# A change to a kernel

A Trainium2 kernel in Tile. Each change is traced through the code before it is run; then its result is given, and at the end why.

## The inputs

From the reference program:

~~~python
D_MODEL = 1024
BATCH = 1
SEQ = 2048
DEPTH = 1
MEM_LEN = 256
HEAD_DIM = 64
CHUNK = 128
A_GROUPS = 4
A_WIDTH = D_MODEL // 2
A_GROUP_W = A_WIDTH // A_GROUPS
SWA_HEADS = 4
SWA_KV_HEADS = 2
SWA_WIDTH = SWA_HEADS * HEAD_DIM
SWA_KV_WIDTH = SWA_KV_HEADS * HEAD_DIM
WINDOW = 128
MEM_HEADS = 4
MEM_WIDTH = MEM_HEADS * HEAD_DIM
MIX_WIDTH = A_WIDTH + SWA_WIDTH + MEM_WIDTH
IN_WIDTH = 2 * A_WIDTH + SWA_WIDTH + 2 * SWA_KV_WIDTH + MEM_WIDTH + MIX_WIDTH
N_BUCKETS = 32
MAX_DISTANCE = 128
EPS = 1e-6
NEG = -1e30
kernel_name = "hymba_gmlp_swa_sink_memxattn_layer"
_drawn_inputs = setup_inputs
def setup_inputs(seed: int = 0) -> dict:
    key = jax.random.key(seed)
    ks = jax.random.split(key, 16)
    f32 = jnp.float32
    x = jax.random.normal(ks[0], (BATCH, SEQ, D_MODEL), f32)
    mem = jax.random.normal(ks[1], (BATCH, MEM_LEN, D_MODEL), f32)
    pre_norm_g = 1.0 + 0.05 * jax.random.normal(ks[2], (DEPTH, D_MODEL), f32)
    post_norm_g = 1.0 + 0.05 * jax.random.normal(ks[3], (DEPTH, D_MODEL), f32)
    mem_norm_g = 1.0 + 0.05 * jax.random.normal(ks[4], (DEPTH, D_MODEL), f32)
    w_in = jax.random.normal(ks[5], (DEPTH, D_MODEL, IN_WIDTH), f32) * D_MODEL ** -0.5
    w_mem_kv = jax.random.normal(ks[6], (DEPTH, D_MODEL, 2 * MEM_WIDTH), f32) * D_MODEL ** -0.5
    v_norm_g = 1.0 + 0.05 * jax.random.normal(ks[7], (DEPTH, A_WIDTH), f32)
    v_norm_b = 0.02 * jax.random.normal(ks[8], (DEPTH, A_WIDTH), f32)
    w_spatial = jax.random.normal(ks[9], (DEPTH, A_GROUPS, CHUNK, CHUNK), f32) * CHUNK ** -0.5
    b_spatial = 1.0 + 0.1 * jax.random.normal(ks[10], (DEPTH, A_GROUPS, CHUNK), f32)
    attn_sinks = 0.5 * jax.random.normal(ks[11], (DEPTH, SWA_HEADS), f32)
    rel_bias = 0.5 * jax.random.normal(ks[12], (N_BUCKETS, SWA_HEADS), f32)
    w_out = jax.random.normal(ks[13], (DEPTH, MIX_WIDTH, D_MODEL), f32) * MIX_WIDTH ** -0.5
    return {"x": x, "mem": mem, "pre_norm_g": pre_norm_g, "post_norm_g": post_norm_g,
            "mem_norm_g": mem_norm_g, "w_in": w_in, "w_mem_kv": w_mem_kv,
            "v_norm_g": v_norm_g, "v_norm_b": v_norm_b, "w_spatial": w_spatial,
            "b_spatial": b_spatial, "attn_sinks": attn_sinks, "rel_bias": rel_bias,
            "w_out": w_out}
def setup_inputs(seed=0):
    import zlib
    import numpy as np
    out = dict(_drawn_inputs(seed))
    spreads = {}
    factors = {'mem_norm_g': 8.0,
     'v_norm_g': 16.544,
     'v_norm_b': 42.891,
     'attn_sinks': 64.0,
     'b_spatial': 5.411,
     'rel_bias': 8.0}
    for name, (base, spread) in spreads.items():
        noise = np.random.default_rng([zlib.crc32(name.encode()), seed]).standard_normal(out[name].shape)
        drawn = base * np.exp(spread * noise) if base else spread * noise
        out[name] = __import__('jax').numpy.asarray(drawn.astype(out[name].dtype))
    for name, factor in factors.items():
        out[name] = (out[name] * factor).astype(out[name].dtype)
    return out
~~~

## The kernel

This version passes the check below. Parts that the changes do not touch are left out, as marked.

~~~python
import math
from contextlib import ExitStack, contextmanager
import concourse.bass as bass
import concourse.tile as tile
from concourse import mybir
from concourse.masks import make_identity
from concourse._compat import with_exitstack
F32 = mybir.dt.float32
F32R = mybir.dt.float32r
AF = mybir.ActivationFunctionType
ALU = mybir.AluOpType
AX = mybir.AxisListType
P = 128
D = 1024
KC = D // P
SEQ = 2048
TS = 512
NT = SEQ // TS
MEM = 256
EPS = 1e-6
NEG = -1e30
GELU_A = 0.044715
GELU_C = math.sqrt(2.0 / math.pi)
SCRATCH = 1024
SCALE = 64 ** -0.5
U_V, U_SV, U_K, U_Q, U_MQ, U_Z, U_U, U_O, U_MK, U_MV = 0, 4, 5, 6, 8, 10, 18, 22, 30, 32
N_UNITS = 34
W_OPS = ("B11", "B21", "B22", "T1", "T2", "T3", "T4")
STORE_AFTER = 6
TURN_SLOT = 30
A_SLOTS0, A_SLOTS = (14, 5, 8, 13, 35, 8, 11), (7, 5, 8, 13, 27, 7, 11)
@with_exitstack
def kernel_body(
    ctx: ExitStack,
# ... lines 35 to 48 left out
):
    nc = tc.nc
    PSUM = bass.MemoryType.PSUM
    hp = ctx.enter_context(tc.tile_pool(name="hp", bufs=1))
    wp = ctx.enter_context(tc.tile_pool(name="wp", bufs=4))
    phase = ctx.enter_context(ExitStack())
    cp = phase.enter_context(tc.tile_pool(name="cp", bufs=1))
    sp = phase.enter_context(tc.tile_pool(name="sp", bufs=2))
    tiny = phase.enter_context(tc.tile_pool(name="tiny", bufs=2))
    ps_mm = ctx.enter_context(tc.tile_pool(name="ps_mm", bufs=4, space=PSUM))
    ps_t = ctx.enter_context(tc.tile_pool(name="ps_t", bufs=4, space=PSUM))
    dram = ctx.enter_context(tc.tile_pool(name="dram", bufs=1, space=bass.MemoryType.DRAM))
    ctx.enter_context(tc.manual_schedule(engines={mybir.EngineType.PE, mybir.EngineType.SP}))
    def f32(ap):
        return ap.bitcast(F32)
    def split(hi, lo, src, lo_engine=None):
        nc.scalar.copy(hi, src)
        (lo_engine or nc.vector).tensor_tensor(lo, src, f32(hi), ALU.subtract)
    order = []
    for t in range(NT):
        order += [(U_V + j, t) for j in range(4)] + [(U_SV, t), (U_K, t), (U_Q, t), (U_Q + 1, t)]
        order += [(U_MQ, t), (U_MQ + 1, t), (U_Z + 4, t), (U_Z + 5, t)]
        if t == 0:
            order += [(U_MK, t), (U_MK + 1, t), (U_MV, t), (U_MV + 1, t)]
        order += [(U_U, t), (U_Z, t), (U_U + 1, t), (U_Z + 1, t), (U_Z + 6, t), (U_Z + 7, t),
                  (U_U + 2, t), (U_Z + 2, t), (U_U + 3, t), (U_Z + 3, t)]
    order += [("T2", 0), ("T2", 1), ("T3", 0), ("T3", 1)]
    ready = {}
    split_d = dram.tile([U_O, P, 2, D], F32, name="split_d")
    stored_at = {u: 1 if u < U_SV else NT if u < U_MQ else 0 for u in range(U_O)}
    wo_d = {op: dram.tile([2, P, 2, D], F32, name=f"wo_{op}") for op in W_OPS}
    yd = dram.tile([NT, KC, P, TS], F32, name="yd")
    sums_d = {n: dram.tile([4, P, TS], F32, name=f"sd_{n}") for n in ("S1", "S4")}
    made, stores = set(), []
    def raw_tile(name, shape=(P, D)):
        return wp.tile(list(shape), F32, tag="wraw", name=name, bufs=3)
    def load_unit(i):
        u, t = order[i]
        if u in wo_d or t > stored_at.get(u, 0):
            return
        raws[i] = raw_tile(f"wraw_{t}_{u}")
        for c in (slice(0, 512), slice(512, D)) if i == 0 else (slice(0, D),):
            nc.sync.dma_start(raws[i][:, c], wst[u][:, c])
            yield
    def split_unit(i):
        u, t = order[i]
        w = wp.tile([P, 2, D], F32R, tag="whl", name=f"whl_{t}_{u}")
        ready[u, t] = w
        if i not in raws:
            nc.sync.dma_start(f32(w), wo_d[u][t] if u in wo_d else split_d[u])
            return
        raw = raws.pop(i)
        for c in (slice(0, 512), slice(512, D)) if i == 0 else (slice(0, D),):
            split(w[:, 0, c], w[:, 1, c], raw[:, c], nc.vector if (i % 3 == 2 and i > 14) or i == 0 else nc.gpsimd)
        if stored_at.get(u) == t:
            stores.append((i, u, w))
    raws, loaded, halved = {}, [0], [0]
    def weight_unit(u, t):
        i = order.index((u, t))
        while halved[0] < min(i + 4, len(order)):
            if loaded[0] == halved[0]:
                list(load_unit(loaded[0]))
                loaded[0] += 1
            split_unit(halved[0])
            halved[0] += 1
        while loaded[0] < min(i + 5, len(order)):
            list(load_unit(loaded[0]))
            loaded[0] += 1
        while stores and stores[0][0] <= i:
            _, v, w = stores.pop(0)
            nc.sync.dma_start(split_d[v], f32(w))
        return ready.pop((u, t))
    def rms_rstd(ss, n, eps, name, tag=""):
        c = ss.shape[-1]
        a = tiny.tile([P, c], F32, tag=f"rs_a{c}", name=f"rsa_{name}")
        nc.vector.tensor_scalar(a, ss, 1.0 / n, eps, ALU.mult, ALU.add)
        r = tiny.tile([P, c], F32, tag=f"rs_r{c}{tag}", name=f"rsr_{name}")
        nc.gpsimd.tensor_tensor(r, a, mhalf[:, :c], ALU.pow)
        return r
    hTs = [hp.tile([P, 2, KC, TS], F32R, name=f"hT{i}") for i in range(2)]
    ident = cp.tile([P, P], F32, name="ident")
    make_identity(nc, ident)
    turn = cp.tile([P, P], F32, name="turn")
    nc.gpsimd.memset(turn, 0.0)
    nc.gpsimd.affine_select(turn, turn, [[1, P]], ALU.not_equal, 1.0, base=1 - P, channel_multiplier=1)
    mhalf = tiny.tile([P, 4], F32, tag="mhalf", name="mhalf", bufs=1)
    nc.vector.memset(mhalf, -0.5)
    colt = tiny.tile([P, 24], F32, tag="colt", name="colt", bufs=1)
    nc.scalar.dma_start(colt, cols)
    rel_t = tiny.tile([33, 4], F32, tag="rel_t", name="rel_t", bufs=1)
    hot_t = sp.tile([33, 383], F32, tag="xk", name="hot_t", bufs=2)
    nc.scalar.dma_start(rel_t, rel)
    nc.scalar.dma_start(hot_t, hot)
    warm = ps_t.tile([P, P], F32, tag="t", name="warm")
    for _ in range(8):
        nc.tensor.matmul(warm, ident, ident, start=True, stop=True)
    g_pre, g_mem = colt[:, 0:8], colt[:, 8:16]
    def token_stats(t):
        ss = tiny.tile([P, 4], F32, tag="ss", name=f"ss_{t}")
        for i in range(4):
            if t > 0:
                xs = raw_tile(f"xs_{t}_{i}")
            elif i % 2 == 0:
                xp = sp.tile([P, 2, D], F32, tag="vhat", name=f"xp_{i}", bufs=1)
            if t == 0:
                xs = xp[:, i % 2, :]
            r0 = t * TS + i * P
            nc.sync.dma_start(xs, x[r0 : r0 + P, :])
            nc.scalar.activation(xs, xs, AF.Square, accum_out=ss[:, i : i + 1])
            if i < 3:
                yield
        yield rms_rstd(ss, D, EPS, f"x{t}", "x")
    def along(rstd, t):
        bc = ps_t.tile([P, TS], F32, tag="t", name=f"bc_{t}")
        for i in range(4):
            nc.tensor.matmul(bc[:, i * P : (i + 1) * P], rstd[:, i : i + 1].broadcast_to([P, P]),
                             ident, start=True, stop=True)
        bcs = sp.tile([P, TS], F32, tag="bcs", name=f"bcs_{t}", bufs=2)
        nc.vector.tensor_copy(bcs, bc)
        return bcs
    def split_h(xk, t, k, bcs):
        hT = hTs[t % 2]
        g = g_pre[:, k : k + 1]
        if bcs is None:
            nc.scalar.mul(hT[:, 0, k, :], xk, g)
            nc.vector.scalar_tensor_tensor(hT[:, 1, k, :], xk, g, f32(hT[:, 0, k, :]), ALU.mult, ALU.subtract)
        else:
            nc.vector.scalar_tensor_tensor(xk, xk, g, bcs, ALU.mult, ALU.mult)
            split(hT[:, 0, k, :], hT[:, 1, k, :], xk)
    def load_h(t, k, bcs):
        xk = sp.tile([P, TS], F32, tag="xk", name=f"xk_{t}_{k}", bufs=2)
        nc.sync.dma_start(xk, xT[t, k])
        split_h(xk, t, k, bcs)
    late = {}
    def group(w, t, tag, pool=None, slot=None, scaled=True):
        ps = (pool or ps_mm).tile([P, TS], F32, tag="t" if pool else "mm", name=f"g_{tag}")
        n = 0
        hT = hTs[t % 2]
        for k in range(KC):
            for wi, hi in ((0, 0), (0, 1), (1, 0)):
                nc.tensor.matmul(ps, w[:, wi, k * P : (k + 1) * P], hT[:, hi, k, :],
                                 start=(n == 0), stop=(n == 3 * KC - 1))
                n += 1
            if slot and k % 2 and k < KC - 1:
                slot(k // 2)
        if t == 0 and scaled:
            sc = sp.tile([P, TS], F32, tag="a", name=f"sc_{tag}", bufs=3)
            nc.vector.tensor_tensor(sc, ps, late["bcs"], ALU.mult)
            ps = sc
        return ps
    wsp = cp.tile([P, 4, P], F32, name="wsp")
    bsp_t = sp.tile([P, 512], F32, tag="xk", name="bsp_t", bufs=2)
    sink_bc = tiny.tile([P, 4], F32, tag="sink_bc", name="sink_bc", bufs=1)
    ones = cp.tile([P, P], F32, name="ones")
    addend = cp.tile([P, 4, P], F32, name="addend")
    g_v = tiny.tile([P, 4], F32, tag="g_v", name="g_v", bufs=1)
    bias = cp.tile([P, 4, 256], F32, name="bias")
    vec_d = dram.tile([4, 383], F32, name="vec_d")
    def load_constants():
        nc.sync.dma_start(wsp, wspT)
        nc.sync.dma_start(bsp_t, bsp.broadcast_to([P, 512]))
        nc.sync.dma_start(sink_bc, sinks.broadcast_to([P, 4]))
        nc.vector.memset(ones, 1.0)
        nc.vector.tensor_scalar(g_v, colt[:, 16:20], 0.25, None, ALU.mult)
        nc.gpsimd.affine_select(wsp, wsp, [[0, 4], [1, P]], ALU.is_ge, 0.0, base=0, channel_multiplier=-1)
    def bias_constants():
        ad = ps_t.tile([P, 4, P], F32, tag="t", name="ad")
        nc.tensor.matmul(ad, ones, wsp, start=True, stop=True)
        for g in range(4):
            nc.vector.scalar_tensor_tensor(addend[:, g, :], ad[:, g, :], colt[:, 20 + g : 21 + g],
                                           bsp_t[:, g * P : (g + 1) * P], ALU.mult, ALU.add)
        nc.vector.tensor_scalar(addend, addend, 0.25, None, ALU.mult)
    def bias_vector():
        bv = ps_t.tile([4, 383], F32, tag="t", name="bv")
        nc.tensor.matmul(bv, rel_t, hot_t, start=True, stop=True)
        bvs = sp.tile([4, 383], F32, tag="e", name="bvs", bufs=3)
        nc.scalar.copy(bvs, bv)
        nc.scalar.dma_start(vec_d, bvs)
    def bias_rows():
        src = bass.AP(tensor=vec_d.tensor, offset=vec_d.offset, ap=[[1, P], [383, 4], [1, 256]])
        late["rows"] = sp.tile([P, 4, 256], F32, tag="O", name="bias_rows", bufs=1)
        nc.sync.dma_start(late["rows"], src)
    def bias_turned():
        for i in range(2):
            hs = slice(2 * i, 2 * i + 2)
            bt = ps_t.tile([P, 2, 256], F32, tag="t", name=f"bt_{i}")
            nc.tensor.matmul(bt, turn, late["rows"][:, hs, :], start=True, stop=True)
            nc.scalar.copy(bias[:, hs, :], bt)
    MK = cp.tile([P, 4, 2, MEM], F32R, name="MK")
    MV = cp.tile([P, 2, 4, 2, 64], F32R, name="MV")
    def prep_memory():
        mts = []
        for i in range(2):
            mts.append(sp.tile([P, 4, MEM], F32, tag=f"S{2 + i}", name=f"mt_{i}", bufs=1))
            nc.sync.dma_start(mts[i], memT[:, 4 * i : 4 * i + 4, :])
        ssm = tiny.tile([P, 2], F32, tag="ssm", name="ssm", bufs=1)
# ... lines 245 to 257 left out
    def memory_along():
        bc = ps_t.tile([P, MEM], F32, tag="t", name="bc_mem")
        for i in range(2):
            nc.tensor.matmul(bc[:, i * P : (i + 1) * P], late["rstd_mem"][:, i : i + 1].broadcast_to([P, P]),
                             ident, start=True, stop=True)
        late["bcs_mem"] = sp.tile([P, MEM], F32, tag="oh", name="bcs_mem", bufs=1)
        nc.scalar.mul(late["bcs_mem"], bc, SCALE)
    def project_memory(mT, slot):
        for u in range(4):
            w = weight_unit((U_MK if u < 2 else U_MV) + u % 2, 0)
            ps = ps_mm.tile([P, MEM], F32, tag="mm", name=f"gm_{u}")
# ... lines 269 to 278 left out
            if u < 2:
                mks = sp.tile([P, MEM], F32, tag="e", name=f"mks_{u}", bufs=3)
# ... lines 281 to 286 left out
            else:
                mvs = sp.tile([P, MEM], F32, tag="e", name=f"mvs_{u}", bufs=3)
                nc.scalar.copy(mvs, ps)
                late[u] = mvs
    def turn_values(u):
        tp = ps_mm.tile([P, 2, 2, 64], F32, tag="mm", name=f"mvt_{u}")
        for i in range(2):
            nc.tensor.transpose(tp[:, i].rearrange("p a b -> p (a b)"), late[u][:, i * P : (i + 1) * P], ident)
        hs = slice(2 * (u - 2), 2 * (u - 2) + 2)
        for i in range(2):
            r, hi = late["rstd_mem"][:, i : i + 1], MV[:, i, hs, 0, :]
            nc.scalar.mul(hi, tp[:, i], r)
            nc.vector.scalar_tensor_tensor(MV[:, i, hs, 1, :], tp[:, i], r, f32(hi), ALU.mult, ALU.subtract)
    KK = cp.tile([P, 2, 2, P + TS], F32R, name="KK")
    SV = cp.tile([P, 5, 2, 2, 64], F32R, name="SV")
    def split_heads(ps, tag, shape_tag):
        S = sp.tile([P, 2, TS], F32R, tag=shape_tag, name=f"S_{tag}", bufs=1)
        for e in range(2):
            src = ps[64 * e : 64 * e + 64, :]
            nc.scalar.copy(S[0:64, e, :], src)
            nc.vector.tensor_tensor(S[64:128, e, :], src, f32(S[0:64, e, :]), ALU.subtract)
        return S
    def window_unit(t, c, S, O, done):
        tag = f"b{t}_{c}"
        first = t == 0 and c == 0
        scale = late["rstd_q"][:, c : c + 1] if t == 0 else SCALE
        Lc = sp.tile([P, 4, P + 4], F32, tag="L", name=f"Lc_{tag}", bufs=4)
        nm = tiny.tile([P, 4], F32, tag="nm4", name=f"nm_{tag}")
        den = tiny.tile([P, 4], F32, tag="den4", name=f"den_{tag}")
        nc.vector.tensor_copy(Lc[:, :, P], sink_bc)
        for kv in range(2):
            hs = slice(2 * kv, 2 * kv + 2)
            lg = ps_t.tile([P, 2, 256], F32, tag="t", name=f"l_{tag}_{kv}")
# ... lines 320 to 326 left out
            L = sp.tile([P, 2, 256], F32, tag="L", name=f"L_{tag}_{kv}", bufs=4)
# ... lines 328 to 336 left out
        tp = ps_t.tile([P, 4, P], F32, tag="t", name=f"tp_{tag}")
        for h in range(4):
            nc.tensor.transpose(tp[:, h, :], Lc[:, h, :P], ident)
        own = sp.tile([P, 2, 4, P], F32R, tag="pT", name=f"po_{tag}")
        split(own[:, 0], own[:, 1], tp)
        if not first:
            prev = sp.tile([P, 2, 4, P], F32R, tag="pT", name=f"pp_{tag}")
# ... lines 344 to 349 left out
        o = ps_t.tile([P, 2, 256], F32, tag="t", name=f"o_{tag}")
# ... lines 351 to 356 left out
        oh = sp.tile([64, 2, 256], F32, tag="oh", name=f"oh_{tag}", bufs=1)
# ... lines 358 to 362 left out
    def memory_unit(t, h, cc, S, O, done):
        tag = f"c{t}_{h}_{cc}"
        lg = ps_t.tile([P, 2, 256], F32, tag="t", name=f"l_{tag}")
# ... lines 366 to 370 left out
        p = sp.tile([P, 2, 256], F32, tag="L", name=f"L_{tag}", bufs=4)
        nm = tiny.tile([P, 2], F32, tag="nm", name=f"nm_{tag}", bufs=4)
        den = tiny.tile([P, 2], F32, tag="den", name=f"den_{tag}", bufs=4)
# ... lines 374 to 383 left out
        tp = ps_t.tile([P, 2, 256], F32, tag="t", name=f"tp_{tag}")
# ... lines 385 to 387 left out
        pT = sp.tile([P, 2, 2, 256], F32R, tag="pT", name=f"pT_{tag}")
        split(pT[:, 0], pT[:, 1], tp)
        yield
        o = ps_t.tile([P, 256], F32, tag="t", name=f"o_{tag}")
        for n, (s, j) in enumerate(((0, 0), (0, 1), (1, 0), (1, 1))):
            nc.tensor.matmul(o, MV[:, j, h].rearrange("p a b -> p (a b)"), pT[:, s, j, :], start=(n == 0), stop=(n == 3))
        oh = sp.tile([64, 256], F32, tag="oh", name=f"oh_{tag}", bufs=1)
        nc.scalar.copy(oh, o[64:128, :])
        r0 = 64 * (h % 2)
        nc.vector.tensor_tensor(O()[r0 : r0 + 64, h // 2, 2 * cc * P : 2 * (cc + 1) * P], o[0:64, :], oh, ALU.add)
        done()
    def gelu2(ps, tag, out_tag, bufs):
        e = sp.tile([P, TS], F32, tag="e", name=f"e_{tag}", bufs=3)
        nc.scalar.activation(e, ps, AF.Square, scale=math.sqrt(GELU_A))
        nc.vector.scalar_tensor_tensor(e, e, 1.0, ps, ALU.add, ALU.mult)
        nc.scalar.activation(e, e, AF.Tanh, scale=GELU_C)
        G = sp.tile([P, TS], F32, tag=out_tag, name=f"G_{tag}", bufs=bufs)
        nc.vector.scalar_tensor_tensor(G, e, 1.0, ps, ALU.add, ALU.mult)
        return G
    def silu2(ps, tag, out_tag, bufs):
        G = sp.tile([P, TS], F32, tag=out_tag, name=f"Z_{tag}", bufs=bufs)
        nc.scalar.activation(G, ps, AF.Tanh, scale=0.5)
        nc.vector.scalar_tensor_tensor(G, G, 1.0, ps, ALU.add, ALU.mult)
        return G
    tick, stores_due = [0], []
    def store_later(dst, src, slots=STORE_AFTER):
        stores_due.append((tick[0] + slots, dst, src))
    def flush_stores(everything=False):
        for s in [s for s in stores_due if everything or s[0] <= tick[0]]:
            stores_due.remove(s)
            nc.sync.dma_start(s[1], s[2])
    def minus(out, a, b):
        nc.vector.tensor_tensor(out, a, b, ALU.subtract)
    @contextmanager
    def behind():
        now = tc.cur_priority
        tc.cur_priority = now + 2000
        yield
        tc.cur_priority = now
    def weight_operands(j, place):
        r, n = {}, {}
        def load(block):
            r[block] = raw_tile(f"wo_{block}_{j}")
            nc.sync.dma_start(r[block], wst[U_O + {"11": 0, "21": 2, "12": 4, "22": 6}[block] + j])
        def operand(op, raw, half):
            i = n.setdefault(op, len(n) % 4)
            w = place[:, :, 2 * i : 2 * i + 2, :]
            with behind():
                split(w[:, 0, half], w[:, 1, half], r[raw][:, half * 512 : half * 512 + 512])
            if half:
                store_later(wo_d[op][j], f32(w).rearrange("p s k n -> p s (k n)"))
        def difference(new, a, b, at, half):
            c = slice(half * 512, half * 512 + 512)
            r[new] = r[at]
            with behind():
                minus(r[new][:, c], r[a][:, c], r[b][:, c])
        def halves(s, f, *args):
            return [(s + half, lambda half=half: f(*args, half)) for half in range(2)]
        yield 2, lambda: (load("11"), load("12"))
        yield from halves(6, operand, "B11", "11")
        yield from halves(9, difference, "T1", "12", "11", "11")
        yield 10, lambda: load("22")
        yield from halves(13, operand, "T1", "T1")
        yield from halves(16, difference, "T3", "22", "12", "12")
        yield from halves(19, operand, "B22", "22")
        yield from halves(22, operand, "T3", "T3")
        yield from halves(25, difference, "T2", "22", "T1", "22")
        yield 27, lambda: load("21")
        yield from halves(29, operand, "T2", "T2")
        yield from halves(32, operand, "B21", "21")
        yield from halves(35, difference, "T4", "21", "T2", "21")
        yield from halves(38, operand, "T4", "T4")
    def first_sums(place):
        def some(k, s):
            r = {}
            def load(block):
                r[block] = raw_tile(f"ya_{block}_{k}", (P, 2, TS))
                t, k0 = int(block[0]) - 1, 4 * (int(block[1]) - 1) + k
                nc.sync.dma_start(r[block], yd[t, k0 : k0 + 2].rearrange("k p n -> p k n"))
            def out(name, src):
                store_later(sums_d[name][k : k + 2].rearrange("k p n -> p k n"), src)
            def operand(i, block, half):
                with behind():
                    split(place[:, 0, 4 * i + k + half, :], place[:, 1, 4 * i + k + half, :], r[block][:, half])
            def combine(into, a, b, op, half):
                with behind():
                    nc.vector.tensor_tensor(r[into][:, half], r[a][:, half], r[b][:, half], op)
            def halves(s, f, *args):
                return [(s + half, lambda half=half: f(*args, half)) for half in range(2)]
            yield s, lambda: [load(b) for b in ("11", "21", "22")]
            yield from halves(s + 4, combine, "21", "11", "21", ALU.subtract)
            yield from halves(s + 6, operand, 1, "21")
            yield from halves(s + 8, combine, "22", "22", "21", ALU.subtract)
            yield from halves(s + 10, operand, 0, "22")
            yield s + 11, lambda: load("12")
            yield from halves(s + 12, combine, "11", "22", "11", ALU.add)
            yield s + 14, lambda: out("S1", r["11"])
            yield from halves(s + 16, combine, "12", "12", "22", ALU.subtract)
            yield s + 18, lambda: out("S4", r["12"])
        yield from some(0, 4)
        yield from some(2, 31)
    for t in range(NT):
        hT = hTs[t % 2]
        vps = [ps_mm.tile([P, TS], F32, tag="mm", name=f"v_{t}_{i}") for i in range(4)]
        if t == 0:
            xj = []
            for j in range(4):
                xj.append(sp.tile([P, 2, TS], F32, tag=f"S{j}", name=f"xj_{j}", bufs=1))
                for n, _ in enumerate(load_unit(j)):
                    ks = slice(n, n + 1) if j == 0 else slice(0, 2)
                    nc.sync.dma_start(xj[j][:, ks], xT[t, 2 * j : 2 * j + 2][ks].rearrange("k p n -> p k n"))
            loaded[0] = 4
            stats = token_stats(t)
            next(stats)
            next(stats)
        for j in range(4):
            if t == 0:
                for kk in range(2):
                    split_h(xj[j][:, kk, :], t, 2 * j + kk, None)
            w = weight_unit(U_V + j, t)
            if t == 0 and j in (1, 2):
                late["rstd"] = next(stats)
            passes = [(hi, wi, kk) for hi, wi in ((0, 0), (1, 0), (0, 1)) for kk in range(2)]
            if t == 0 and j == 0:
                passes.sort(key=lambda p: p[2])
            by_bank = j == 3 or (j == 0 and t > 0)
            steps = [(i, *s) for i in range(4) for s in passes] if by_bank else [(i, *s) for s in passes for i in range(4)]
            for i, hi, wi, kk in steps:
                nc.tensor.matmul(vps[i], hT[:, hi, 2 * j + kk, i * P : (i + 1) * P],
                                 w[:, wi, kk * 512 : (kk + 1) * 512],
                                 start=(j == 0 and (hi, wi, kk) == passes[0]),
                                 stop=(j == 3 and (hi, wi, kk) == passes[-1]))
            tick[0] += 4
            flush_stores()
            if t == 0 and j == 0:
                bias_vector()
            if t == 0 and j == 1:
                bias_rows()
            if t == 0 and j == 3:
                load_constants()
                prep = prep_memory()
                next(prep)
        vhat = sp.tile([P, 4, 4, P], F32, tag="vhat", name=f"vhat_{t}", bufs=1)
        for i in range(4):
            v = vps[i]
            if t == 0:
                v = sp.tile([P, TS], F32, tag="a", name=f"sc_v{i}", bufs=3)
                nc.scalar.activation(v, vps[i], AF.Copy, scale=late["rstd"][:, i : i + 1])
            G = gelu2(v, f"v{t}_{i}", "G", 2)
            st = tiny.tile([P, 4, 6], F32, tag="st", name=f"st_{t}_{i}")
            mv = tiny.tile([P, 4, 2], F32, tag="mv", name=f"mv_{t}_{i}")
            for g in range(4):
                nc.vector.bn_stats(st[:, g, :], G[:, g * P : (g + 1) * P])
            for g in range(4):
                nc.vector.bn_aggr(mv[:, g, :], st[:, g, :])
            rv = rms_rstd(mv[:, :, 1], 1, 4 * EPS, f"v{t}_{i}")
            nb = tiny.tile([P, 4], F32, tag="nb", name=f"nb_{t}_{i}")
            nc.vector.scalar_tensor_tensor(nb, mv[:, :, 0], -1.0, rv, ALU.mult, ALU.mult)
            for g in range(4):
                nc.scalar.activation(vhat[:, i, g, :], G[:, g * P : (g + 1) * P], AF.Identity,
                                     bias=nb[:, g : g + 1], scale=rv[:, g : g + 1])
        if t == 0:
            zero = sp.tile([P, 256], F32, tag="oh", name="zero", bufs=1)
# ... lines 551 to 553 left out
        else:
            nc.vector.tensor_copy(KK[:, :, :, 0:P], f32(KK[:, :, :, TS : TS + P]))
            nc.gpsimd.tensor_copy(SV[:, 0], f32(SV[:, 4]))
        def rstd_along(i):
            if t == 0 and i == 2:
                late["bcs"] = along(late["rstd"], t)
                late["rstd_q"] = tiny.tile([P, 4], F32, tag="rstd_q", name="rstd_q", bufs=1)
                nc.vector.tensor_scalar(late["rstd_q"], late["rstd"], SCALE, None, ALU.mult)
        svs = group(weight_unit(U_SV, t), t, f"sv{t}", ps_t, rstd_along)
        if t > 0:
            ps, svs = svs, sp.tile([P, TS], F32, tag="e", name=f"svs_{t}", bufs=3)
            nc.scalar.copy(svs, ps)
        ps = group(weight_unit(U_K, t), t, f"k{t}", ps_t)
        for kv in range(2):
            src = ps[64 * kv : 64 * kv + 64, :]
            split(KK[0:64, kv, 0, P:], KK[0:64, kv, 1, P:], src)
            nc.scalar.copy(KK[64:128, kv, :, P:], f32(KK[0:64, kv, :, P:]))
        def values(i):
            if i == 0:
                tp = ps_t.tile([P, 4, 2, 64], F32, tag="t", name=f"svt_{t}")
                for c in range(4):
                    nc.tensor.transpose(tp[:, c].rearrange("p a b -> p (a b)"), svs[:, c * P : (c + 1) * P], ident)
                split(SV[:, 1:5, :, 0, :], SV[:, 1:5, :, 1, :], tp)
        q0 = group(weight_unit(U_Q, t), t, f"q{t}_0", slot=values, scaled=False)
        SB, SC, O, ZB = [split_heads(q0, f"q{t}_0", "S0")], [], {}, {}
        if t == 0:
            bias_constants()
            bias_turned()
        def out_tile(name):
            if name not in O:
                O[name] = sp.tile([P, 2, TS], F32, tag="O", name=f"O{name}_{t}", bufs=1)
            return O[name]
        def finish(name, k, z):
            for i in range(2):
                nc.vector.scalar_tensor_tensor(ZB[z + i], O[name][:, i, :], 0.5, ZB[z + i], ALU.mult, ALU.mult)
                store_later(yd[t, k + i], ZB[z + i])
        def unit(n):
            if n < 4:
                return window_unit(t, n, SB, out_tile("B"), (lambda: finish("B", 4, 0)) if n == 3 else (lambda: None))
            h, cc = divmod(n - 4, 2)
            return memory_unit(t, h, cc, SC[h // 2], lambda: out_tile("C"),
                               (lambda: finish("C", 6, 2)) if n == 11 else (lambda: None))
        stages = {}
        for n in range(12):
            aw, dw, bw, cw, am, bm, cm = A_SLOTS if t else A_SLOTS0
            a, b, c = (aw + dw * n, bw, cw) if n < 4 else (am + 3 * (n - 4), bm, cm)
            for d, stage in ((0, 2), (b, 1), (c, 0)):
                stages.setdefault(a + d, []).append((stage, n))
        running = {}
        at = [0]
        n_slots = 60 if t else 68
        jobs = {}
        if t + 1 < NT:
            def stats_next():
                late["next"] = next(gen)
            def along_next():
                late["bcs_next"] = along(late["next"], t + 1)
            gen = token_stats(t + 1)
            s_stats, s_along, step = (n_slots - 25, n_slots - 15, 1.6) if t else (n_slots - 20, n_slots - 10, 1)
            for i in range(4):
                jobs.setdefault(s_stats + 2 * i, []).append(stats_next)
            jobs.setdefault(s_along, []).append(along_next)
            for k in range(KC):
                jobs.setdefault(s_along + 1 + int(step * k), []).append(lambda k=k: load_h(t + 1, k, late["bcs_next"]))
        if t:
            for s, job in first_sums(hTs[0]) if t == NT - 1 else weight_operands(t - 1, hTs[1 - t % 2]):
                jobs.setdefault(s, []).append(job)
        def slot(_=None):
            tick[0] += 1
            flush_stores()
            for job in jobs.pop(at[0], []):
                job()
            for stage, n in sorted(stages.pop(at[0], [])):
                if stage == 2:
                    running[n] = unit(n)
                next(running[n], None)
            if t == 0 and at[0] == TURN_SLOT:
                turn_values(3)
            at[0] += 1
        def slotted(u, tag, scaled=True):
            ps = group(weight_unit(u, t), t, tag, slot=slot, scaled=scaled)
            return ps
        SB.append(split_heads(slotted(U_Q + 1, f"q{t}_1", False), f"q{t}_1", "S1"))
        slot()
        for i in range(2):
            if t == 0:
                late["mT"] = next(prep)
            SC.append(split_heads(slotted(U_MQ + i, f"mq{t}_{i}", False), f"mq{t}_{i}", f"S{2 + i}"))
            slot()
        def gate_bc(i):
            ps = slotted(U_Z + 4 + i, f"z{t}_{4 + i}")
            ZB[i] = silu2(ps, f"z{t}_{4 + i}", "ZB", 2)
            slot()
        def gate_a(g):
            U = gelu2(slotted(U_U + g, f"u{t}_{g}"), f"u{t}_{g}", "G", 2)
            pg = ps_t.tile([P, 4, P], F32, tag="t", name=f"sg_{t}_{g}")
            for i in range(4):
                nc.tensor.matmul(pg[:, i, :], vhat[:, i, g, :], wsp[:, g, :], start=True, stop=True)
            a = sp.tile([P, 4, P], F32, tag="a", name=f"a_{t}_{g}", bufs=3)
# ... lines 653 to 657 left out
            Z = silu2(slotted(U_Z + g, f"z{t}_{g}"), f"z{t}_{g}", "G", 2)
# ... lines 659 to 673 left out
    def place(i, half):
        return hTs[i][:, :, 4 * half : 4 * half + 4, :]
    def load_operand(op, i, half):
        for j in range(2):
            nc.sync.dma_start(f32(hTs[i][:, :, 4 * half + 2 * j : 4 * half + 2 * j + 2, :]),
                              wo_d[op][j].rearrange("p s (k n) -> p s k n", k=2))
        return place(i, half)
# ... lines 681 to 683 left out
    B11 = load_operand("B11", 1, 0)
    flush_stores(True)
    phase.close()
    p2 = ctx.enter_context(tc.tile_pool(name="p2", bufs=1))
    tiny2 = ctx.enter_context(tc.tile_pool(name="tiny2", bufs=2))
    gpost_bc = p2.tile([P, D], F32, name="gpost_bc")
    mhalf2 = tiny2.tile([P, 4], F32, tag="mhalf2", name="mhalf2", bufs=1)
    nc.vector.memset(mhalf2, -0.5)
    def rows(w):
        return lambda s, k: w[:, s, k, :]
    def pieces(ws):
        return lambda s, k: ws[k // 2][:, s, (k % 2) * 512 : (k % 2) * 512 + 512]
    ctx.enter_context(tc.manual_schedule(engines={getattr(mybir.EngineType, e) for e in ("PE", "SP", "DVE", "Activation", "Pool")}))
    lo, hi = slice(0, 512), slice(512, D)
    yraw, yops, held = {}, {}, {}
    def load_y(n, p):
        a = p2.tile([P, 4, TS], F32, tag=f"y{PLACES[p][n]}", name=f"y{n}_{p}")
        src = sums_d[n] if n in sums_d else yd[2 * p + int(n[0]) - 1, 4 * (int(n[1]) - 1) : 4 * int(n[1])]
        nc.sync.dma_start(a, src.rearrange("k p n -> p k n"))
        yraw[n, p] = a
    PLACES = ({"11": 0, "12": 1, "S1": 2, "22": 3, "S4": 4}, {"11": 0, "22": 1, "21": 2, "12": 3, "S2": 4})
    def combine(new, a, op, b, p, half, into=None):
        ks = slice(2 * half, 2 * half + 2)
        if (new, p) not in yraw:
            yraw[new, p] = yraw[into, p] if into else p2.tile([P, 4, TS], F32, tag=f"y{PLACES[p][new]}", name=f"y{new}_{p}")
        nc.vector.tensor_tensor(yraw[new, p][:, ks], yraw[a, p][:, ks], yraw[b, p][:, ks], op)
    def rounded(name, p, half):
        if half == 0:
            yops[name, p] = p2.tile([P, 2, 4, TS], F32R, tag="yop", name=f"yop_{name}_{p}", bufs=2)
        ks = slice(2 * half, 2 * half + 2)
        nc.scalar.copy(yops[name, p][:, 0, ks], yraw[name, p][:, ks])
    def rest(name, p, half):
        ks = slice(2 * half, 2 * half + 2)
        w = yops[name, p]
        nc.vector.tensor_tensor(w[:, 1, ks], yraw[name, p][:, ks], f32(w[:, 0, ks]), ALU.subtract)
    def squares(o, c, ss, col):
        junk = p2.tile([P, 512], F32, tag="junk", name="junk")
        nc.scalar.activation(junk, o[:, c], AF.Square, accum_out=ss[:, col : col + 1])
    def times_g(o, c):
        nc.vector.tensor_tensor(o[:, c], o[:, c], gpost_bc[:, c], ALU.mult)
    n_xr = [0]
    def residual_load(t, m):
        if n_xr[0] % 4 == 3:
            xr = p2.tile([P, D], F32, tag="xr", name=f"xr_{t}_{m}")
        else:
            xr = raw_tile(f"xr_{t}_{m}")
        n_xr[0] += 1
        nc.sync.dma_start(xr, x[t * TS + m * P : t * TS + (m + 1) * P, :])
        held["xr", t, m] = xr
    def row_scale(ss, t, m):
        a = tiny2.tile([P, 1], F32, tag="a1", name=f"a1_{t}_{m}", bufs=4)
        nc.vector.tensor_scalar(a, ss[:, 0:1], 1.0 / D, EPS, ALU.mult, ALU.add)
        nc.vector.scalar_tensor_tensor(a, ss[:, 1:2], 1.0 / D, a, ALU.mult, ALU.add)
        r = tiny2.tile([P, 1], F32, tag="r1", name=f"r1_{t}_{m}", bufs=4)
        nc.gpsimd.tensor_tensor(r, a, mhalf2[:, 0:1], ALU.pow)
        held["r", t, m] = r
    def rows_end(o, t, m, c=slice(0, D)):
        xr = held["xr", t, m]
        nc.vector.scalar_tensor_tensor(o[:, c], o[:, c], held["r", t, m], xr[:, c], ALU.mult, ALU.add)
    def rows_out(o, t, m, c=slice(0, D), queue=None):
        (queue or nc.sync).dma_start(out[t * TS + m * P : t * TS + (m + 1) * P, c], o[:, c])
    work = {}
    def at(step, f, *args):
        work.setdefault(step, []).append((f, args))
    A, B = {}, {"B11": rows(B11), "T2": pieces(T2), "T3": pieces(T3)}
    def weights(op, i, half):
        B[op] = rows(load_operand(op, i, half))
    at(0, weights, "B21", 1, 1)
    for n in ("11", "12"):
        at(0, load_y, n, 0)
    at(0, lambda: nc.sync.dma_start(gpost_bc, gpost.broadcast_to([P, D])))
    at(0, load_y, "S1", 0)
    at(7, weights, "T1", 0, 0)
    at(8, load_y, "22", 0)
    at(8, weights, "T4", 0, 1)
    at(11, weights, "B22", 1, 0)
    at(12, load_y, "S4", 0)
    at(12, load_y, "11", 1)
    at(13, load_y, "22", 1)
    at(15, load_y, "21", 1)
    at(19, load_y, "12", 1)
    at(27, weights, "B11", 1, 0)
    at(39, weights, "B22", 1, 0)
    for i in range(4):
        at((4, 6, 7, 9)[i], rounded, ("11", "12")[i // 2], 0, i % 2)
# ... lines 769 to 775 left out
    for half in range(2):
        at(17 + half, combine, "S3", "11", ALU.subtract, "21", 1, half, "21")
        at(22 + half, combine, "S2", "22", ALU.subtract, "S3", 1, half)
        for name, s in (("S2", 24), ("S3", 28), ("11", 32), ("12", 36)):
            at(s + half, rounded, name, 1, half)
            at(s + half, rest, name, 1, half)
        at(34 + half, combine, "S1", "S2", ALU.add, "11", 1, half, "S3")
        at(42 + half, combine, "S4", "12", ALU.subtract, "S2", 1, half, "12")
    osa, osb, ssa, ssb = ([[None] * 4, [None] * 4] for _ in range(4))
    def end_of(rows_of, ss_of, p, t, m, s):
        at(s, lambda: rows_end(rows_of[p][m], t, m))
        at(s + 1, lambda: rows_out(rows_of[p][m], t, m))
    for m in range(4):
        for p in range(2):
            for t, s in ((2 * p + 1, 19 + m), (2 * p, (26 if p == 0 else 23) + m)):
                at(28 * p + s, residual_load, t, m)
            end_of(osb, ssb, p, 2 * p + 1, m, 28 * p + (26 if p == 0 else 22) + m)
        end_of(osa, ssa, 0, 0, m, (30, 31, 32, 33)[m])
        if m < 2:
            end_of(osa, ssa, 1, 2, m, 28 + 26 + m)
    def do_work(step, now):
        for f, args in work.pop(step, []):
            if (f is rounded) == now:
                f(*args)
            else:
                work.setdefault(step, []).append((f, args))
    def product(a, w, banks, first):
        for m in range(4):
            n = 0
            for k in range(4):
                for s, v in ((0, 0), (0, 1), (1, 0)):
                    nc.tensor.matmul(banks[m], a(s, k)[:, m * P : (m + 1) * P], w(v, k),
                                     start=first and n == 0, stop=n == 11, skip_group_check=not first)
                    n += 1
            yield m
    def y_rows(name, p):
        if p == 0 and name in ("S2", "S3"):
            return rows(place(0, 0 if name == "S2" else 1))
        return rows(yops[name, p])
    step = 0
    for p in range(2):
        ta, tb = 2 * p, 2 * p + 1
        oa = osa[p] = [p2.tile([P, D], F32, tag=f"oa{m}", name=f"oa{m}_{p}") for m in range(4)]
        ob = osb[p] = [p2.tile([P, D], F32, tag=f"ob{m}", name=f"ob{m}_{p}") for m in range(4)]
        sa = ssa[p] = [tiny2.tile([P, 2], F32, tag=f"ssa{m}", name=f"ssa{m}_{p}") for m in range(4)]
        sb = ssb[p] = [tiny2.tile([P, 2], F32, tag=f"ssb{m}", name=f"ssb{m}_{p}") for m in range(4)]
        p6 = [o[:, lo] for o in ob]
        X = Y = Z = None
        for name, w in (("S2", "T2"), ("S3", "T3"), ("11", "B11"), ("12", "B21"), ("S1", "T1"), ("22", "T4"), ("S4", "B22")):
            first = name in ("S2", "11", "S1", "22")
            if name in ("S2", "22"):
                X = [ps_t.tile([P, 512], F32, tag="t", name=f"X{m}_{p}_{name}") for m in range(4)]
            if name in ("11", "S1"):
                Y = [ps_mm.tile([P, 512], F32, tag="mm", name=f"Y{m}_{p}_{name}") for m in range(4)]
            banks = X if name in ("S2", "S3", "22") else Y
            for m in product(y_rows(name, p), B[w], banks, first):
# ... lines 832 to 839 left out
                elif name == "S3":
                    nc.scalar.copy(ob[m][:, hi], c)
                    do_work(step, True)
                elif name == "11":
                    do_work(step, True)
                    nc.vector.tensor_tensor(oa[m][:, hi], c, p6[m], ALU.add)
                    nc.vector.tensor_tensor(ob[m][:, lo], c, ob[m][:, hi], ALU.add)
                elif name == "12":
                    nc.scalar.copy(oa[m][:, lo], c)
                    do_work(step, True)
                    squares(oa[m], lo, sa[m], 0)
                else:
                    o, cs, ss, into = {"S1": (ob[m], hi, sb[m], lo), "22": (ob[m], lo, sb[m], lo),
                                       "S4": (oa[m], hi, sa[m], hi)}[name]
                    do_work(step, True)
                    nc.vector.tensor_tensor(o[:, cs], c, o[:, into], ALU.add)
                    squares(o, cs, ss, int(cs is hi))
                do_work(step, False)
                if name == "12":
                    times_g(oa[m], lo)
                elif name in ("S1", "22", "S4"):
                    if name == "22":
                        row_scale(sb[m], tb, m)
                    elif name == "S4":
                        row_scale(sa[m], ta, m)
                    times_g(o, cs)
                step += 1
    rows_end(osa[1][2], 2, 2)
    rows_out(osa[1][2], 2, 2)
    for c, q in ((lo, nc.sync), (hi, nc.scalar)):
        rows_end(osa[1][3], 2, 3, c)
        rows_out(osa[1][3], 2, 3, c, q)
    for s in sorted(work):
        do_work(s, False)
_ORDER = ["x", "xT", "mem", "memT", "wst", "cols", "gpost", "wspT", "bsp", "sinks", "rel", "hot"]
def _bucket_pattern():
# ... lines 876 to 886 left out
    hot[n_buckets, ~valid] = NEG
    return hot
def kernel(**inputs):
    import numpy as np
    import concourse.bacc as bacc
    from concourse.bass_utils import run_bass_kernel_spmd
    a = {k: np.asarray(v) for k, v in inputs.items()}
    x = a["x"][0]
    mem = a["mem"][0]
    w_in, w_mem, w_out = a["w_in"][0], a["w_mem_kv"][0], a["w_out"][0]
    def by_rows(w):
        return w.reshape(KC, P, w.shape[1]).transpose(1, 0, 2)
    def channels(w, c0):
        return by_rows(w[:, c0 : c0 + P]).reshape(P, D)
    def row_pairs(w, c0, j):
        return by_rows(w[:, c0 : c0 + 512])[:, 2 * j : 2 * j + 2].reshape(P, D)
# ... lines 903 to 908 left out
    def column(v):
        return v.reshape(-1, P).T
# ... lines 911 to 927 left out
    args = [nc.dram_tensor(n, v.shape, mybir.dt.from_np(v.dtype), kind="ExternalInput").ap()
            for n, v in arrays.items()]
    args.append(nc.dram_tensor("out", (SEQ, D), F32, kind="ExternalOutput").ap())
# ... lines 931 to 935 left out
~~~

## The check

Each version is built for the chip and then run in the instruction-level simulator with its race detector on. The run must end, and the outputs must be finite and agree with the reference within bounds. A version can fail by a data race, a semaphore race, a deadlock, NaN or inf, wrong values, a read of memory that it has not written, or a refusal by the build. The simulator fills memory that was never written with NaN and refuses most reads of bytes that still belong to an earlier tile. Tile gives a tile its slot at its first write; tiles of one tag take their slots in the order in which the code first writes them, while other ready work may be reordered; a deadlock over slots is found when the kernel is built.

## Change 1, to the kernel above

~~~diff
--- before.py
+++ after.py
@@ -28,7 +28,7 @@
 W_OPS = ("B11", "B21", "B22", "T1", "T2", "T3", "T4")
 STORE_AFTER = 6
 TURN_SLOT = 30
-A_SLOTS0, A_SLOTS = (14, 5, 8, 13, 35, 8, 11), (7, 5, 8, 13, 27, 7, 11)
+A_SLOTS0, A_SLOTS = (14, 5, 8, 13, 35, 7, 11), (7, 5, 8, 13, 27, 7, 11)
 @with_exitstack
 def kernel_body(
     ctx: ExitStack,
@@ -75,7 +75,7 @@
     order += [("T2", 0), ("T2", 1), ("T3", 0), ("T3", 1)]
     ready = {}
     split_d = dram.tile([U_O, P, 2, D], F32, name="split_d")
-    stored_at = {u: 1 if u < U_SV else NT if u < U_MQ else 0 for u in range(U_O)}
+    stored_at = {u: 1 if u < U_SV else 2 if u < U_MQ else 0 for u in range(U_O)}
     wo_d = {op: dram.tile([2, P, 2, D], F32, name=f"wo_{op}") for op in W_OPS}
     yd = dram.tile([NT, KC, P, TS], F32, name="yd")
     sums_d = {n: dram.tile([4, P, TS], F32, name=f"sd_{n}") for n in ("S1", "S4")}
@@ -145,15 +145,23 @@
     g_pre, g_mem = colt[:, 0:8], colt[:, 8:16]
     def token_stats(t):
         ss = tiny.tile([P, 4], F32, tag="ss", name=f"ss_{t}")
+        if t > 0:
+            parts = tiny.tile([P, 2, 4], F32, tag="ss2", name=f"ss2_{t}")
+            for i in range(4):
+                for c in range(2):
+                    xs = sp.tile([P, TS], F32, tag="xk", name=f"xs_{t}_{i}_{c}", bufs=2)
+                    nc.sync.dma_start(xs, x[t * TS + i * P : t * TS + (i + 1) * P, c * 512 : c * 512 + 512])
+                    nc.scalar.activation(xs, xs, AF.Square, accum_out=parts[:, c, i : i + 1])
+                    if i < 3 or c == 0:
+                        yield
+            nc.vector.tensor_tensor(ss, parts[:, 0], parts[:, 1], ALU.add)
+            yield rms_rstd(ss, D, EPS, f"x{t}", "x")
+            return
         for i in range(4):
-            if t > 0:
-                xs = raw_tile(f"xs_{t}_{i}")
-            elif i % 2 == 0:
+            if i % 2 == 0:
                 xp = sp.tile([P, 2, D], F32, tag="vhat", name=f"xp_{i}", bufs=1)
-            if t == 0:
-                xs = xp[:, i % 2, :]
-            r0 = t * TS + i * P
-            nc.sync.dma_start(xs, x[r0 : r0 + P, :])
+            xs = xp[:, i % 2, :]
+            nc.sync.dma_start(xs, x[i * P : (i + 1) * P, :])
             nc.scalar.activation(xs, xs, AF.Square, accum_out=ss[:, i : i + 1])
             if i < 3:
                 yield
@@ -465,7 +473,7 @@
                 t, k0 = int(block[0]) - 1, 4 * (int(block[1]) - 1) + k
                 nc.sync.dma_start(r[block], yd[t, k0 : k0 + 2].rearrange("k p n -> p k n"))
             def out(name, src):
-                store_later(sums_d[name][k : k + 2].rearrange("k p n -> p k n"), src)
+                store_later(sums_d[name][k : k + 2].rearrange("k p n -> p k n"), src, 4)
             def operand(i, block, half):
                 with behind():
                     split(place[:, 0, 4 * i + k + half, :], place[:, 1, 4 * i + k + half, :], r[block][:, half])
@@ -484,10 +492,33 @@
             yield s + 14, lambda: out("S1", r["11"])
             yield from halves(s + 16, combine, "12", "12", "22", ALU.subtract)
             yield s + 18, lambda: out("S4", r["12"])
-        yield from some(0, 4)
-        yield from some(2, 31)
+        yield from some(0, -26)
+        yield from some(2, -4)
     for t in range(NT):
         hT = hTs[t % 2]
+        n_slots = 60 if t else 68
+        jobs = {}
+        if t + 1 < NT:
+            def stats_next():
+                late["next"] = next(gen)
+            def along_next():
+                late["bcs_next"] = along(late["next"], t + 1)
+            gen = token_stats(t + 1)
+            s_stats, s_along, step = (n_slots - 33, n_slots - 15, 1.6) if t else (n_slots - 28, n_slots - 10, 1)
+            for i in range(8):
+                jobs.setdefault(s_stats + 2 * i, []).append(stats_next)
+            jobs.setdefault(s_along, []).append(along_next)
+            for k in range(KC):
+                jobs.setdefault(s_along + 1 + int(step * k), []).append(lambda k=k: load_h(t + 1, k, late["bcs_next"]))
+        if t:
+            for s, job in first_sums(hTs[0]) if t == NT - 1 else weight_operands(t - 1, hTs[1 - t % 2]):
+                jobs.setdefault(s, []).append(job)
+        def run_jobs(first, last):
+            for s in range(first, last):
+                for job in jobs.pop(s, []):
+                    job()
+            tick[0] += 4
+            flush_stores()
         vps = [ps_mm.tile([P, TS], F32, tag="mm", name=f"v_{t}_{i}") for i in range(4)]
         if t == 0:
             xj = []
@@ -517,8 +548,7 @@
                                  w[:, wi, kk * 512 : (kk + 1) * 512],
                                  start=(j == 0 and (hi, wi, kk) == passes[0]),
                                  stop=(j == 3 and (hi, wi, kk) == passes[-1]))
-            tick[0] += 4
-            flush_stores()
+            run_jobs(4 * j - 28, 4 * j - 24)
             if t == 0 and j == 0:
                 bias_vector()
             if t == 0 and j == 1:
@@ -563,19 +593,22 @@
         if t > 0:
             ps, svs = svs, sp.tile([P, TS], F32, tag="e", name=f"svs_{t}", bufs=3)
             nc.scalar.copy(svs, ps)
+        run_jobs(-12, -8)
         ps = group(weight_unit(U_K, t), t, f"k{t}", ps_t)
         for kv in range(2):
             src = ps[64 * kv : 64 * kv + 64, :]
             split(KK[0:64, kv, 0, P:], KK[0:64, kv, 1, P:], src)
             nc.scalar.copy(KK[64:128, kv, :, P:], f32(KK[0:64, kv, :, P:]))
+        run_jobs(-8, -4)
         def values(i):
-            if i == 0:
+            if i == (t == 0):
                 tp = ps_t.tile([P, 4, 2, 64], F32, tag="t", name=f"svt_{t}")
                 for c in range(4):
                     nc.tensor.transpose(tp[:, c].rearrange("p a b -> p (a b)"), svs[:, c * P : (c + 1) * P], ident)
                 split(SV[:, 1:5, :, 0, :], SV[:, 1:5, :, 1, :], tp)
         q0 = group(weight_unit(U_Q, t), t, f"q{t}_0", slot=values, scaled=False)
         SB, SC, O, ZB = [split_heads(q0, f"q{t}_0", "S0")], [], {}, {}
+        run_jobs(-4, 0)
         if t == 0:
             bias_constants()
             bias_turned()
@@ -601,23 +634,6 @@
                 stages.setdefault(a + d, []).append((stage, n))
         running = {}
         at = [0]
-        n_slots = 60 if t else 68
-        jobs = {}
-        if t + 1 < NT:
-            def stats_next():
-                late["next"] = next(gen)
-            def along_next():
-                late["bcs_next"] = along(late["next"], t + 1)
-            gen = token_stats(t + 1)
-            s_stats, s_along, step = (n_slots - 25, n_slots - 15, 1.6) if t else (n_slots - 20, n_slots - 10, 1)
-            for i in range(4):
-                jobs.setdefault(s_stats + 2 * i, []).append(stats_next)
-            jobs.setdefault(s_along, []).append(along_next)
-            for k in range(KC):
-                jobs.setdefault(s_along + 1 + int(step * k), []).append(lambda k=k: load_h(t + 1, k, late["bcs_next"]))
-        if t:
-            for s, job in first_sums(hTs[0]) if t == NT - 1 else weight_operands(t - 1, hTs[1 - t % 2]):
-                jobs.setdefault(s, []).append(job)
         def slot(_=None):
             tick[0] += 1
             flush_stores()
@@ -739,9 +755,10 @@
         held["r", t, m] = r
     def rows_end(o, t, m, c=slice(0, D)):
         xr = held["xr", t, m]
-        nc.vector.scalar_tensor_tensor(o[:, c], o[:, c], held["r", t, m], xr[:, c], ALU.mult, ALU.add)
-    def rows_out(o, t, m, c=slice(0, D), queue=None):
-        (queue or nc.sync).dma_start(out[t * TS + m * P : t * TS + (m + 1) * P, c], o[:, c])
+        held["out", t, m] = into = xr if t < 2 else o
+        nc.vector.scalar_tensor_tensor(into[:, c], o[:, c], held["r", t, m], xr[:, c], ALU.mult, ALU.add)
+    def rows_out(t, m, c=slice(0, D), queue=None):
+        (queue or nc.sync).dma_start(out[t * TS + m * P : t * TS + (m + 1) * P, c], held["out", t, m][:, c])
     work = {}
     def at(step, f, *args):
         work.setdefault(step, []).append((f, args))
@@ -762,7 +779,7 @@
     at(13, load_y, "22", 1)
     at(15, load_y, "21", 1)
     at(19, load_y, "12", 1)
-    at(27, weights, "B11", 1, 0)
+    at(29, weights, "B11", 1, 0)
     at(39, weights, "B22", 1, 0)
     for i in range(4):
         at((4, 6, 7, 9)[i], rounded, ("11", "12")[i // 2], 0, i % 2)
@@ -784,15 +801,17 @@
     osa, osb, ssa, ssb = ([[None] * 4, [None] * 4] for _ in range(4))
     def end_of(rows_of, ss_of, p, t, m, s):
         at(s, lambda: rows_end(rows_of[p][m], t, m))
-        at(s + 1, lambda: rows_out(rows_of[p][m], t, m))
+        at(s + 1, lambda: rows_out(t, m))
     for m in range(4):
-        for p in range(2):
-            for t, s in ((2 * p + 1, 19 + m), (2 * p, (26 if p == 0 else 23) + m)):
-                at(28 * p + s, residual_load, t, m)
-            end_of(osb, ssb, p, 2 * p + 1, m, 28 * p + (26 if p == 0 else 22) + m)
-        end_of(osa, ssa, 0, 0, m, (30, 31, 32, 33)[m])
+        at(19 + m, residual_load, 1, m)
+        end_of(osb, ssb, 0, 1, m, 26 + m)
+        at(30 + m, residual_load, 0, m)
+        end_of(osa, ssa, 0, 0, m, (34, 35, 38, 39)[m])
+        at(47 + m, residual_load, 3, m)
+        end_of(osb, ssb, 1, 3, m, 50 + m)
+        at(51 + m, residual_load, 2, m)
         if m < 2:
-            end_of(osa, ssa, 1, 2, m, 28 + 26 + m)
+            end_of(osa, ssa, 1, 2, m, 54 + m)
     def do_work(step, now):
         for f, args in work.pop(step, []):
             if (f is rounded) == now:
@@ -865,10 +884,10 @@
                     times_g(o, cs)
                 step += 1
     rows_end(osa[1][2], 2, 2)
-    rows_out(osa[1][2], 2, 2)
+    rows_out(2, 2)
     for c, q in ((lo, nc.sync), (hi, nc.scalar)):
         rows_end(osa[1][3], 2, 3, c)
-        rows_out(osa[1][3], 2, 3, c, q)
+        rows_out(2, 3, c, q)
     for s in sorted(work):
         do_work(s, False)
 _ORDER = ["x", "xT", "mem", "memT", "wst", "cols", "gpost", "wspT", "bsp", "sinks", "rel", "hot"]
~~~

### Trace

1. The hunks in order.
- `A_SLOTS0`: the sixth number goes from 8 to 7, a memory-unit stage at t=0.
- `stored_at`: units 4..7 are stored at t=2 and reloaded from `split_d` at t=3.
- `token_stats`: for t>0, eight half rows in tag `xk`, plus a new tiny tile `ss2` of [P,2,4].
- `first_sums`: stores come 4 ticks after their job, starts move to -26 and -4.
- The job table moves to the top of the t loop. `run_jobs` covers slots -28..-1 and adds 4 ticks per call.
- `values` runs at i==1 for t=0.
- `rows_end` for t<2 writes into `xr`, and `rows_out` sends `held["out"]`.
- `B11` reload goes from step 27 to 29.
- Residual loads and row ends get new steps. For t=0 the ends are (34, 35, 38, 39).
- The tail calls follow the new signature.

2. `stored_at`. Does the store of unit 4 at t=2 precede its load at t=3? `order` has 22 entries per t for t>0. `split_unit` runs at most 3 entries ahead, while `stores[0][0] <= i` flushes once the unit itself is consumed. The store is issued about 19 units before the load. `split_d[v]` is written under the same name, in the same [P,2,D] layout. At t=3 no raw weight tile is loaded at all. Closed.

3. `token_stats`. Yields: i=0..2 give 6, i=3 c=0 gives one, and `rms_rstd` gives the eighth. `for i in range(8)` calls `stats_next` eight times, so `late["next"]` ends as r. Slots at t=0 are 40..54, with `along` at 58; at t>0 they are 27..41, with `along` at 45. All eight columns of `parts` are written before the add into `ss`. Each `xk` tile is released by its Square before the second next load needs it, and that Square waits on no later DMA. `bsp_t`, also in `xk`, is last read in `bias_constants`, before slot 0. Closed.

4. `first_sums` at t=3: can the SP queue block on a raw slot that only a later SP store frees? `wraw` has 3 buffers. Call the tick at j=0 T.
- Slot -26 (j=0) loads 11, 21, 22. The previous raws, from `weight_operands(1, ...)`, had their last use at slot 39 of t=2.
- 21 is last read at s+9 = -17 (j=2); `load("12")` at -15 (j=3) takes its place.
- S1's `out` at -12 runs at tick T+16, due T+20. `run_jobs(-12, -8)` ends at T+20 and flushes it.
- S4's `out` at -8 runs at T+20, due T+24, flushed at the end of `run_jobs(-8, -4)`.
- `some(2, -4)` loads three tiles in `run_jobs(-4, 0)`, after both stores. 22 was last read at -9.

The second pass loads 12 at slot 7, after 21's last read at slot 5. No SP cycle exists.

5. Who owns `hTs[0]` at t=3? The current hT is `hTs[1]`; all t=2 groups reading `hTs[0]` are earlier in PE order, and Tile orders the writes behind those reads. The `yd` blocks read belong to t=0 and 1 and were stored long before.

6. `values` at t=0: slot callbacks arrive with 0, 1, 2, so i==1 occurs once. `svs` sits in tag `a` with 3 buffers, and only K's scaled tile follows it there. `A_SLOTS0`: its memory stage moves one slot earlier; memory_unit is partly left out, but the printed stages remain in order 2, 1, 0. Nothing adverse is shown.

7. Second phase: PE, SP, DVE, Activation and Pool are all manual, so each engine follows code order. Each p has 28 steps, four per product: S2 0-3, S3 4-7, 11 8-11, 12 12-15, S1 16-19, 22 20-23, S4 24-27; for p=1 add 28.

8. Residual tiles, where every fourth uses `xr` and the others `wraw`. t=1 loads at 19..22, ends 26..29, outs 27..30. t=0 loads at 30..33: the slot of (1,0) is sent at 27, (1,1) at 28, (1,2) at 29, and `xr` of (1,3) at 30 before its reuse at 33. t=3 loads at 47..50, after t=0's last out at 40. t=2 loads at 51..54: the tile of (3,m) is read at 50+m, each one step earlier. These close.

9. `B11` at 29 overwrites place(1,0), which held B22, read by S4 in steps 24..27. The next B11 product starts at 36. B22 at 39 comes after the m=3 matmuls of "11" are emitted. Closed.

10. `ob` tiles: `p2` has bufs=1 and tag `ob{m}`. The old tile's last read is now `rows_end` at 26+m. The new tile cannot be written before step 28, and if S2 writes at 28+m the read is two steps earlier. The S2 lines are left out; S3's `nc.scalar.copy(ob[m][:, hi], c)` is at 32+m. No fault is printed here.

11. `oa` tiles: tag `oa{m}`, bufs=1, so `oa2_1` needs `oa2_0` released. By what step must the old rows be finished? The printed write is under "11": `nc.vector.tensor_tensor(oa[m][:, hi], c, p6[m], ALU.add)`, at step 36+m. The last reader of the old tile is `rows_end(osa[0][m], 0, m)`.
- m=0: read at 34, write at 36. In order.
- m=1: read at 35, write at 37. In order.
- m=2: read at 38, write at 38.
- m=3: read at 39, write at 39.

Which comes first within step 38? The "11" branch calls `do_work(step, True)`, which runs only `rounded`, then writes `oa[m]`. Only afterwards does `do_work(step, False)` run `rows_end`. So DVE has the first printed write of `oa2_1` ahead of the read of `oa2_0`.

12. Can anything free the slot first? `rows_end` writes into `xr` but still reads `o[:, c]` of the old tile, so the release depends on it. DVE is in the manual set, so the read cannot move ahead of the write. Were a left-out S2 line to write `oa` earlier, the slot would be demanded sooner still. The old code ended these rows at 30..33, before 36. Two instructions on one queue therefore wait on each other.

13. Weighing: the cycle at step 38 is independent of timing and is found when slots are assigned, before simulation. Step 39 repeats it for m=3. The rest traced closes. The forecast is a deadlock over the slot of tag `oa2`.

Verdict before the run: it deadlocks (chance of passing: 4 in 100).

### Result

The version deadlocked.

~~~text
DeadlockException: Deadlock detected!
Tile oa2_1_6644 (needed by I-6846, InstTensorTensor from kernel.py::864) is waiting for a slot of tag 'oa2' of pool 'p2' (bufs=1); all of that tag's slots are held by oa2_0_6081.
If the tiles on a line above must be live at the same time, raise bufs= for their tag or give some of them another tag.
  line 950, in kernel: with tile.TileContext(nc, schedule_with_timeline_sim=True) as tc:
~~~

## Trying a fix

Step 11 found this fault. `oa2_1_6644` is the second-pass `oa` tile for m=2, I-6846 its "11" addition on `oa[m][:, hi]`, and `oa2_0_6081` the holder awaiting `rows_end(0, 2)`. The numbers 38 and 39 set it off; each row end needs an earlier step.

~~~diff
--- before.py
+++ after.py
@@ -807,5 +807,5 @@
         end_of(osb, ssb, 0, 1, m, 26 + m)
         at(30 + m, residual_load, 0, m)
-        end_of(osa, ssa, 0, 0, m, (34, 35, 38, 39)[m])
+        end_of(osa, ssa, 0, 0, m, (34, 35, 36, 37)[m])
         at(47 + m, residual_load, 3, m)
         end_of(osb, ssb, 1, 3, m, 50 + m)
~~~

Reads of the old `oa` tiles now fall at 34 to 37 and the first printed writes of the new ones at 36 to 39, two steps apart for every m, with m=3 mended too. The residual tiles, loaded at 30 to 33, are present, and their stores at 35 to 38 precede the loads from 47. The main risk is a value or race fault elsewhere in the change that the failed build hid. Chance of passing: 88 in 100.

The patched version passed the check.

The run confirms that the build now orders the second phase and that the outputs agree, though the patched version was not run on a chip. The patch cures the fault. It moves the row ends of m=2 and m=3 of t=0 two steps earlier, which is still four steps later than before the change, and keeps the rest. The other hunks passed together and none was tested alone. The printed lines show no further place to mend.

## Why change 1 failed

The deciding rule comes from the description of the check: a tile takes its slot at its first write, so with bufs=1 the old tile's last read must come before that write on an engine that follows code order. Before the change `(30, 31, 32, 33)[m]` kept these lines safe: every old row was read by `rows_end` six steps, and by its store five steps, before the first printed write of its successor, so the order inside a shared step never mattered.

On a chip. The build stops while the instructions are being ordered, so no program exists and nothing reaches a chip.

The trace in hindsight. The forecast of a deadlock was right. Steps 11 and 12 decided it, and both hold. Steps 6 and 10 leaned on left-out lines: the memory unit's stages and the S2 writes of `ob`. The patched version keeps both places unchanged, and its pass settles them for the simulator. It also settles step 12's doubt about an earlier left-out write of `oa`: with the old row of m=2 read at step 36, no write of its successor before that read can stand.

To carry over. When row ends are moved later in a hand-ordered phase whose tiles have bufs=1, compare each old tile's last read with the new tile's first write. On the same engine the read must come first, including the order inside a shared step; on another engine the read must not depend on anything ordered after that write.
